# A change to a kernel

A Trainium2 kernel in Tile. Each change is traced through the code before it is run; then its result is given, and at the end why.

## The inputs

From the reference program:

~~~python
D_MODEL = 1024
BATCH = 1
SEQ = 512
DEPTH = 1
CHUNK = 128
RET_HEADS = 4
RET_DK = 128
RET_DV = 256
RET_QK_W = RET_HEADS * RET_DK
RET_V_W = RET_HEADS * RET_DV
SGU_GROUPS = 4
SGU_W = 1024
SGU_GW = SGU_W // SGU_GROUPS
D_FF = 2816
CONV_W = 3
ROPE_BASE = 10000.0
EPS = 1e-6
IN_SPLITS = (RET_QK_W, RET_QK_W, RET_V_W, RET_V_W, SGU_W, SGU_W, D_MODEL, D_MODEL)
IN_W = sum(IN_SPLITS)
kernel_name = "hybrid_retention_sgu_convffn_block"
_drawn_inputs = setup_inputs
def setup_inputs(seed: int = 0) -> dict:
    key = jax.random.key(seed)
    ks = jax.random.split(key, 20)
    f32 = jnp.float32
    nrm = lambda k, shape, s: jax.random.normal(k, shape, f32) * s
    gamma0 = 1.0 - 2.0 ** (-5.0 - np.arange(RET_HEADS, dtype=np.float32))
    logit0 = jnp.asarray(np.log(gamma0) - np.log1p(-gamma0), f32)
    return {
        "x": nrm(ks[0], (BATCH, SEQ, D_MODEL), 1.0),
        "g_pre_mix": 1.0 + nrm(ks[1], (D_MODEL,), 0.05),
        "w_in": nrm(ks[2], (D_MODEL, IN_W), D_MODEL ** -0.5),
        "ret_decay_logit": logit0[None, :] + nrm(ks[3], (2, RET_HEADS), 0.1),
        "sgu_ln_g": 1.0 + nrm(ks[4], (SGU_W,), 0.05),
        "sgu_ln_b": nrm(ks[5], (SGU_W,), 0.02),
        "w_spatial": nrm(ks[6], (SGU_GROUPS, CHUNK, CHUNK), CHUNK ** -0.5),
        "b_spatial": nrm(ks[7], (SGU_GROUPS, CHUNK), 0.02),
        "w_ret_o": nrm(ks[8], (RET_V_W, D_MODEL), RET_V_W ** -0.5),
        "w_sgu_o": nrm(ks[9], (SGU_W, D_MODEL), SGU_W ** -0.5),
        "w_out": nrm(ks[10], (D_MODEL, D_MODEL), D_MODEL ** -0.5),
        "g_post_mix": 1.0 + nrm(ks[11], (D_MODEL,), 0.05),
        "g_pre_ffn": 1.0 + nrm(ks[12], (D_MODEL,), 0.05),
        "w_up": nrm(ks[13], (D_MODEL, 2 * D_FF), D_MODEL ** -0.5),
        "conv_w": nrm(ks[14], (CONV_W, 2 * D_FF), CONV_W ** -0.5),
        "conv_b": nrm(ks[15], (2 * D_FF,), 0.02),
        "w_down": nrm(ks[16], (D_FF, D_MODEL), D_FF ** -0.5),
        "g_post_ffn": 1.0 + nrm(ks[17], (D_MODEL,), 0.05),
    }
def setup_inputs(seed=0):
    import zlib
    import numpy as np
    out = dict(_drawn_inputs(seed))
    spreads = {}
    factors = {'sgu_ln_b': 4.193, 'b_spatial': 4.633, 'conv_b': 3.396}
    for name, (base, spread) in spreads.items():
        noise = np.random.default_rng([zlib.crc32(name.encode()), seed]).standard_normal(out[name].shape)
        drawn = base * np.exp(spread * noise) if base else spread * noise
        out[name] = __import__('jax').numpy.asarray(drawn.astype(out[name].dtype))
    for name, factor in factors.items():
        out[name] = (out[name] * factor).astype(out[name].dtype)
    return out
~~~

## The kernel

This version passes the check below. Parts that the changes do not touch are left out, as marked.

~~~python
from contextlib import ExitStack
import numpy as np
import concourse.bass as bass
import concourse.tile as tile
from concourse import mybir
from concourse.masks import make_identity
from concourse._compat import with_exitstack
F32 = mybir.dt.float32
F32R = mybir.dt.float32r
AF = mybir.ActivationFunctionType
ALU = mybir.AluOpType
P = 128
D = 1024
S = 512
NT = S // P
KD = D // P
DFF = 2816
NF = DFF // P
H = 4
DK = 128
DV = 256
EPS = 1e-6
NW = 146
SV0, U0, GATE0, GATE1 = 24, 32, 40, 72
UW = 4
LOOK = 4
NBLK = 66
WARM = 17
RES_OUT = 6
DOWN0 = NW - NF
DP = 9
WHOLE = NF - 2 * DP
EAGER = 8
UP0 = DOWN0 - 2 * NF
EARLY = 4
QK = (4, 0, 5, 1, 6, 2, 7, 3)
COUPLES = [(i, i + 1) for i in range(4, 22, 2)]
PRE, FFNG, LNG, LNB = 0, 8, 16, 24
CW, CB = 32, 32 + 3 * 2 * NF
DEC = CB + 2 * NF
NPAR = DEC + 8
@with_exitstack
def tile_block(ctx: ExitStack, tc, xT, x, wall, par, cs, wsp, bsp, gpost, gffn, out):
    nc = tc.nc
    sb = ctx.enter_context(tc.tile_pool(name="sb", bufs=1))
    pp = ctx.enter_context(tc.tile_pool(name="pp", bufs=8, space=bass.MemoryType.PSUM))
    dp_ = ctx.enter_context(tc.tile_pool(name="dp", bufs=1, space=bass.MemoryType.DRAM))
    uid = [0]
    def nm(s):
        uid[0] += 1
        return f"{s}_{uid[0]}"
    def blk(dt=F32, n="blk", shape=(P, S)):
        return sb.tile(list(shape), dt, tag="blk", bufs=NBLK, name=nm(n))
    pads = {"hi192": 16, "lo64": 32}
    def pad(n):
        if n in pads:
            const("pad_" + n, [P, pads.pop(n)])
    def hi192(n, dt=F32R):
        pad("hi192")
        return sb.tile([P, S], dt, tag="hi192", bufs=5, name=nm(n))
    def lo64(n, dt=F32R):
        pad("lo64")
        return sb.tile([P, S], dt, tag="lo64", bufs=5, name=nm(n))
    def tmp(n="tmp", shape=(P, S)):
        return sb.tile(list(shape), F32, tag="tmp", bufs=6, name=nm(n))
    def halves(n):
        return [blk(n=n), blk(n=n)]
    def small(n, w, bufs=2):
        return sb.tile([P, w], F32, tag=n, bufs=bufs, name=nm(n))
    def ps(shape=(P, S)):
        return pp.tile(list(shape), F32, tag="ps", name=nm("ps"))
    def const(n, shape):
        return sb.tile(list(shape), F32, tag=n, bufs=1, name=n)
    def copy(o, i):
        return nc.scalar.activation(out=o, in_=i, func=AF.Copy)
    def two(t):
        return t.rearrange("p (n c) -> p n c", n=2)
    def turns(t, f=None):
        v_ = t.rearrange("p (n c) -> p c n", n=2)
        return v_ if f is None else v_[:, f, :]
    def in_turn(o):
        return o.rearrange("p (c n) -> p n c", n=2)
    def as32(t):
        return t.bitcast(F32)
    low = [None]
    def split(hi, lo, src):
        copy(hi, src)
        low[0] = nc.vector.tensor_sub(lo, src, as32(hi)).ins
    RES1 = NW - 22 - 44
    RES0 = RES1 - RES_OUT
    FORMS = ("B11", "B21", "T1", "T2", "T3", "T4", "B22")
    units = []
    i = 0
    while i < NW:
        pair = [(f, i) for f in FORMS]
        if i == SV0:
# ... lines 97 to 99 left out
            i = U0
        elif U0 + UW <= i < GATE0:
            units += pair
            i += 2
        elif GATE0 <= i < GATE1:
            units += pair[:4] + [("blk", i + 2)] + pair[4:] + [("blk", i + 3)]
            i += 4
        elif i == UP0 + 2 * COUPLES[0][0]:
            for a, b in COUPLES:
                pair = [(f, UP0 + 2 * a) for f in FORMS]
                units += pair[:4] + [("blk", UP0 + 2 * b)] + pair[4:] + [("blk", UP0 + 2 * b + 1)]
            i = UP0 + 2 * COUPLES[-1][1] + 2
        elif i == DOWN0:
            for _ in range(2):
                pairs = [[("q", i + j), ("t", i + j)] for j in range(DP)]
# ... lines 115 to 121 left out
    v = nc.vector
    w_ready, w_pos, w_held, w_raw = {}, [0, 0], [0], {}
    def raw_tile():
        return sb.tile([P, 1024], F32, tag="raw", bufs=4, name=nm("raw"))
    AT_64, AT_192 = 16, 48
    def slot(n, at=0, w=1024):
        return sb.tile([P, 1088], F32R, tag="w4", bufs=9, name=nm(n))[:, at : at + w]
    def w_block(i):
        raw = raw01[i] if i < 2 else raw_tile()
        resident = RES0 <= i < RES1
        if i > 1:
            nc.sync.dma_start(raw, wall[i])
        if resident:
            hi, lo = [], []
            for c in range(2):
                h_, l_ = blk(F32R, "wh"), blk(F32R, "wl")
                split(h_, l_, raw[:, c * S : (c + 1) * S])
                hi.append(h_)
                lo.append(l_)
        else:
            at = AT_192 if i >= DOWN0 else AT_64 if UP0 <= i < UP0 + EARLY else 0
            hi, lo = slot("wh", at), slot("wl", at)
            if i < 2:
                first_blocks(i, hi, lo, raw)
            else:
                with behind():
                    split(hi, lo, raw)
        return hi, lo
    def w_form(form, i):
        if form == "B11":
            a, b = raw_tile(), raw_tile()
            nc.sync.dma_start(a, wall[i])
            nc.sync.dma_start(b, wall[i + 1])
            w_raw["B11"], w_raw["B12"] = a[:, :S], a[:, S:]
            w_raw["B22"], w_raw["B21"] = b[:, :S], b[:, S:]
        elif form == "T1":
            t = raw_tile()
            w_raw["T1"], w_raw["T2"], w_raw["T3"], w_raw["T4"] = t[:, :S], t[:, S:], w_raw["B12"], t[:, S:]
            nc.vector.tensor_add(w_raw["T1"], w_raw["B11"], w_raw["B12"])
            if i < UP0:
                nc.vector.tensor_add(w_raw["T3"], w_raw["B12"], w_raw["B22"])
            else:
                nc.gpsimd.dma_start(w_raw["T3"], wall[i + 1, :, :S], accum_op=ALU.add)
            eng = nc.vector if i < GATE0 or i >= UP0 else nc.gpsimd
            eng.tensor_tensor(out=w_raw["T2"], in0=w_raw["T1"], in1=w_raw["B22"], op=ALU.add)
        elif form == "T4":
            eng = nc.vector if i < GATE0 or i >= UP0 else nc.gpsimd
            eng.tensor_tensor(out=w_raw["T4"], in0=w_raw["T2"], in1=w_raw["B21"], op=ALU.add)
        w = slot("wf", 0, 1088)
        lo, hi = w[:, AT_64 : AT_64 + S], w[:, S + AT_192 : 2 * S + AT_192]
        split(hi, lo, w_raw[form])
        return hi, lo
    def w_down(form, i):
        if form == "q":
            raw = w_raw["q"] = raw_tile()
            nc.sync.dma_start(raw, wall[i])
            raw = raw[:, : 3 * 256]
        else:
            b, raw = w_raw["q"], raw_tile()
            two = "p (n c) -> p n c"
            nc.vector.tensor_tensor(
                out=raw[:, :512].rearrange(two, n=2), in0=b[:, :512].rearrange(two, n=2),
                in1=b[:, None, 768:].to_broadcast([P, 2, 256]), op=ALU.add,
            )
            nc.vector.tensor_add(raw[:, 512:768], raw[:, :256], b[:, 256:512])
            nc.vector.tensor_add(raw[:, 768:], raw[:, 512:768], b[:, 512:768])
        w = 768 if form == "q" else 1024
        at = 0 if form == "q" and (i - DOWN0) % (DP + WHOLE // 2) < 2 else AT_192
        hi, lo = slot("dh", at, w), slot("dl", at, w)
        split(hi, lo, raw)
        return hi, lo
    s_sum, s_22 = {}, {}
    def w_sv(form, kp):
        def load(n):
            raw = raw_tile()
            nc.sync.dma_start(raw, wall[SV0 + 2 * n + kp])
            return raw
        def add(raw):
            for i in range(2):
                v.tensor_add(s_sum[kp][i], s_sum[kp][i], raw[:, i * S : (i + 1) * S])
        hi, lo = slot("sh"), slot("sl")
        if form == "s11":
            s_sum[kp] = halves("sb")
            for i in range(2):
                nc.sync.dma_start(s_sum[kp][i], wall[SV0 + kp, :, i * S : (i + 1) * S])
        elif form == "sT1":
            add(load(2))
        elif form == "sT2":
            s_22[kp] = load(3)
            add(s_22[kp])
        elif form == "s22":
            split(hi, lo, s_22[kp])
        elif form == "sT3":
            raw = load(2)
            nc.gpsimd.dma_start(raw, wall[SV0 + 6 + kp], accum_op=ALU.add)
            split(hi, lo, raw)
        elif form == "s21":
            split(hi, lo, load(1))
            for i in range(2):
                f = slice(i * S, (i + 1) * S)
                nc.gpsimd.dma_start(s_sum[kp][i], wall[SV0 + 2 + kp, :, f], accum_op=ALU.add)
        if form in ("s11", "sT1", "sT2", "sT4"):
            for i in range(2):
                f = slice(i * S, (i + 1) * S)
                split(hi[:, f], lo[:, f], s_sum[kp][i])
        return hi, lo
    def w_unit(u):
        return w_block(u[1]) if u[0] == "blk" else (w_down if u[0] in "qt" else w_sv if u[0][0] == "s" else w_form)(*u)
    def w_size(u):
        return 2 if u[0] in ("blk", "q", "t") or u[0][0] == "s" else 1
    def w_get(look=LOOK):
        i = w_pos[0]
        w_pos[0] += 1
        room = 2 * look + (2 if w_size(units[i]) == 2 else 0)
        n = sum(w_size(u) for u in units[i : w_pos[1]])
        while w_pos[1] < len(units) and (w_pos[1] <= i or n + w_size(units[w_pos[1]]) <= max(room, 9 if look == LOOK else 0)):
            u = units[w_pos[1]]
            w_ready[w_pos[1]] = w_unit(u)
            w_pos[1] += 1
            n += w_size(u)
        return w_ready.pop(i)
    def mm3(o, ah, al, bh, bl, start, stop, skip=False):
        nc.tensor.matmul(o, ah, bh, start=start, stop=False, skip_group_check=skip)
        nc.tensor.matmul(o, ah, bl, start=False, stop=False, skip_group_check=skip)
        nc.tensor.matmul(o, al, bh, start=False, stop=stop, skip_group_check=skip)
# ... lines 247 to 251 left out
    PIECES = slice(0, P), slice(P, S), slice(S, 2 * S)
    HALVES = slice(0, S), slice(S, 2 * S)
    for wp in PIECES[:2]:
        nc.scalar.dma_start(raw01[0][:, wp], wall[0, :, wp])
    nc.sync.dma_start(x01[0][:, T0], xT[0, :, T0])
    nc.sync.dma_start(part[:, : PRE + KD], par[:, : PRE + KD])
    nc.sync.dma_start(x01[0][:, T1], xT[0, :, T1])
    nc.sync.dma_start(raw01[0][:, PIECES[2]], wall[0, :, PIECES[2]])
    nc.sync.dma_start(x01[1], xT[1])
    for f in HALVES:
        nc.sync.dma_start(raw01[1][:, f], wall[1, :, f])
    nc.sync.dma_start(part[:, PRE + KD :], par[:, PRE + KD :])
    wact = const("wact", [P, 16])
    copy(wact, nc.const_aps.tensor(0.0, (P, 16), F32))
    warm = nc.const_aps.tensor(1.0, (P, 2 * P), mybir.dt.bfloat16)
    def col(i):
        return part[:, i : i + 1]
    xh, xl, xg = [], [], {}
    def x_piece(k, t, f):
        return two(t[:, 2 * f.start : 2 * f.stop]) if k == 0 else two(t)[:, :, f]
    def x_high(k, t, f=slice(0, 256)):
        return nc.scalar.activation(out=two(xh[k])[:, :, f], in_=x_piece(k, t, f), func=AF.Copy, scale=col(PRE + k))
    def load_x(k):
        xh.append(blk(F32R, "xh"))
        xl.append(blk(F32R, "xl"))
        if k < 2:
            return x01[k]
        t = tmp("xT")
        nc.sync.dma_start(t, xT[k])
        with behind():
            x_high(k, t)
        return t
    def x_low(k, t, f=slice(0, 256)):
        return nc.vector.scalar_tensor_tensor(
            out=two(xl[k])[:, :, f], in0=x_piece(k, t, f), scalar=col(PRE + k), in1=as32(two(xh[k])[:, :, f]),
            op0=ALU.mult, op1=ALU.subtract,
        )
    lasts = []
    def behind():
        both = ExitStack()
        for ins in lasts:
            both.enter_context(tc.issue_after(ins))
        return both
    def first_blocks(i, hi, lo, raw):
        last = {}
        def w_high(f, eng=copy):
            return eng(hi[:, f], raw[:, f])
        def w_low(f):
            return nc.vector.tensor_sub(lo[:, f], raw[:, f], as32(hi[:, f]))
# ... lines 301 to 311 left out
    def x_scaled(k, t):
        xg[k] = blk(n="xg")
        o = xg[k]
        if k == 0:
            o = o.rearrange("p (n s c) -> p s n c", n=2, s=2)
            t = t.rearrange("p (s n c) -> p s n c", n=2, s=2)
        nc.scalar.activation(out=o, in_=t, func=AF.Copy, scale=col(PRE + k))
# ... lines 319 to 321 left out
    for _ in range(WARM):
        nc.tensor.matmul(qk[7][:, 0 : 2 * P], warm[:, 0:P], warm, start=True, stop=True)
    xts = []
    for k in range(KD):
# ... lines 326 to 332 left out
        if k == 2:
            copy(hold[:, 0:16], as32(xl[1])[:, 0:16])
        wh, wl = w_get(1 if k < 4 else LOOK if k < KD - 1 else 2)
        if k == 0:
            for half in range(2):
                for f in (X0, X1) if half == 0 else (slice(0, 256),):
                    for a, b in ((wh, xh), (wl, xh), (wh, xl)):
                        for m in range(4 * half, 4 * half + 4):
                            nc.tensor.matmul(
                                qk[m][:, 2 * f.start : 2 * f.stop], a[:, m * P : (m + 1) * P], turns(b[0], f),
                                start=a is wh and b is xh and f.start == 0, stop=False, skip_group_check=True,
                            )
            continue
        if k > 1 and (k - 2) % 4 < 2:
            x_scaled(k - 2, xts[k - 2])
        for m in QK if k == KD - 1 else range(8):
# ... lines 349 to 351 left out
    def x_forms(k, a=None, b=None, forms=forms):
        a, b = a or xg[k], b or xg[k + 4]
        s_ = blk(n="xs")
        nc.vector.tensor_sub(s_[:, T0], a[:, T1], b[:, T1])
        nc.vector.tensor_sub(s_[:, T1], s_[:, T0], a[:, T0])
        nc.vector.tensor_sub(a[:, T0], a[:, T0], a[:, T1])
        nc.vector.tensor_add(a[:, T1], b[:, T0], s_[:, T1])
        for names, s_ in (("S1", "S2"), s_), (("S3", "S4"), a):
            h_, l_ = blk(F32R, "sh"), blk(F32R, "sl")
            split(h_, l_, s_)
            for n, t in zip(names, (T0, T1)):
                forms[n].append((h_[:, t], l_[:, t]))
# ... lines 364 to 366 left out
    nhalf = const("nhalf", [P, 16])
    nc.gpsimd.memset(nhalf, -0.5)
    def rsqrt(o, v, scale, w):
        t = small("rs", 16, 4)
        nc.gpsimd.tensor_scalar(
            out=t[:, :w], in0=v, scalar1=scale, scalar2=EPS, op0=ALU.mult, op1=ALU.add
        )
        nc.gpsimd.tensor_tensor(out=o, in0=t[:, :w], in1=nhalf[:, :w], op=ALU.pow)
    ss = const("ss", [P, 16])
    for t in range(NT):
# ... lines 377 to 393 left out
    nc.scalar.activation(out=la, in_=la, func=AF.Exp)
    v.tensor_scalar(out=lb, in0=la, scalar1=2.0, scalar2=None, op0=ALU.add)
    v.reciprocal(out=lb, in_=lb)
    v.tensor_mul(la, la, lb)
    v.tensor_mul(lb, la, la)
    v.tensor_scalar(out=lc, in0=lb, scalar1=1.0 / 21, scalar2=None, op0=ALU.mult)
    for c in range(19, 1, -2):
        v.scalar_tensor_tensor(
            out=lc, in0=lc, scalar=1.0 / c, in1=lb, op0=ALU.add, op1=ALU.mult
        )
    v.scalar_tensor_tensor(out=lc, in0=lc, scalar=1.0, in1=la, op0=ALU.add, op1=ALU.mult)
    with behind():
        v.tensor_scalar(out=lg, in0=lgt, scalar1=0.0, scalar2=None, op0=ALU.min)
    v.scalar_tensor_tensor(
        out=lg, in0=lc, scalar=-2.0, in1=lg, op0=ALU.mult, op1=ALU.add
    )
    v.tensor_scalar(out=lg[:, 4:8], in0=lg[:, 4:8], scalar1=-1.0, scalar2=None, op0=ALU.mult)
    def iota(o, pattern, base, mult):
        nc.gpsimd.iota(
            o, pattern=pattern, base=base, channel_multiplier=mult,
            allow_small_or_imprecise_dtypes=True,
        )
# ... lines 416 to 433 left out
    for i, m in enumerate(QK):
# ... lines 435 to 437 left out
        else:
            copied = copy(two(raw[m]), in_turn(qk[m])).ins
    for i, m in enumerate(QK):
        swapped[m] = blk(n="swap")
        for a, b in ((0, 64), (64, 0)):
            nc.gpsimd.dma_start(swapped[m][a : a + 64], raw[m][b : b + 64])
    rb = ps()
    for t in range(NT):
# ... lines 446 to 453 left out
    with tc.issue_after(copied):
        spread = copy(rbc, rb).ins
    copy(wst[:, 0:1], rbc[:, 0:1])
    v.tensor_mul(cosr, cosr, rbc)
    lasts[:] = spread, v.tensor_mul(sinr, sinr, rbc).ins
    def power(o, e, g):
        nc.scalar.activation(out=o, in_=e, func=AF.Exp, scale=lg[:, g : g + 1])
    def decays(h):
        w, o = near[:, (2 + h % 2) * P : (3 + h % 2) * P], tmp("dec")
        v.tensor_scalar(out=w, in0=near[:, :P], scalar1=lg[:, h : h + 1], scalar2=None, op0=ALU.mult)
        v.scalar_tensor_tensor(
            out=w, in0=near[:, P : 2 * P], scalar=lg[:, 4 + h : 5 + h], in1=w, op0=ALU.mult, op1=ALU.add
        )
        q = o.rearrange("p (q n) -> p q n", q=4)
        for i in (0, 3):
            nc.scalar.activation(out=q[:, i], in_=w, func=AF.Exp)
        power(q[:, 1], dist[:, 2 * P : 3 * P], h)
        power(q[:, 2], dist[:, :P], 4 + h)
        return o
    def rotary(m):
        a, b = blk(n="rot"), swapped[m]
        v.tensor_mul(a, raw[m], cosr)
        v.tensor_mul(b, b, sinr)
        v.tensor_add(a, a, b)
        return a
    def four(t):
        return t.rearrange("p (i n c) -> p i n c", i=2, n=2)
    def four_in_turn(o):
        return o.rearrange("p (i c n) -> p i n c", i=2, n=2)
    def parts(src, n, held=True):
        h_, l_ = (hi192(n), lo64(n)) if held else (blk(F32R, n), blk(F32R, n))
        split(h_, l_, src)
        return h_, l_
    def parts_in_turn(src, n):
        h_, l_ = blk(F32R, n), blk(F32R, n)
        split(four(h_), four(l_), four_in_turn(src))
        return h_, l_
    hd = {}
    def prep(h):
        k = rotary(4 + h)
        kp = parts(k, "k")
        q = rotary(h)
        qp = parts_in_turn(q, "q")
        xi = tmp("xi")
        for i, g in enumerate((4 + h, h)):
            power(xi[:, i * 256 : (i + 1) * 256], xe[:, i * 256 : (i + 1) * 256], g)
        v.tensor_mul(q, q, xi)
        hd[h] = [qp, kp, parts(q, "qx"), k]
    def k_rows(h):
        k = hd[h][3]
        p = ps()
        for t in range(NT):
            nc.tensor.transpose(p[:, t * P : (t + 1) * P], k[:, t * P : (t + 1) * P], ident)
        kt = tmp("kt")
        v.tensor_mul(
            kt.rearrange("p (t d) -> p t d", t=NT),
            p.rearrange("p (t d) -> p t d", t=NT),
            zt[:, h, :, None].to_broadcast([P, NT, P]),
        )
        hd[h][3] = parts(kt, "kz")
# ... lines 514 to 528 left out
    def v_evac(acc, nh):
        for t in range(NT):
            h_, l_ = blk(F32R, "vh"), blk(F32R, "vl")
            nc.scalar.activation(out=h_, in_=acc[t], func=AF.Copy, scale=rstd[:, t : t + 1])
            v.scalar_tensor_tensor(
                out=l_, in0=acc[t], scalar=rstd[:, t : t + 1], in1=as32(h_),
                op0=ALU.mult, op1=ALU.subtract,
            )
            vh[t, nh], vl[t, nh] = h_, l_
# ... lines 538 to 563 left out
    def states(h):
        nh, e = h // 2, slice((h % 2) * DV, (h % 2 + 1) * DV)
        kh, kl = hd[h][3]
        s = ps()
        for d in range(2):
            for i in range(2):
                t = 2 * d + i
                c = slice(t * P, (t + 1) * P)
                mm3(s[:, d * DV : (d + 1) * DV], kh[:, c], kl[:, c], turns(vh[t, nh][:, e]), turns(vl[t, nh][:, e]),
                    i == 0, i == 1)
        return parts_in_turn(s, "st")
# ... lines 575 to 602 left out
    def shift(o, r):
        nc.gpsimd.tensor_tensor(out=o, in0=o, in1=r, op=ALU.mult)
    def scaled_to(t, r, o):
        nc.scalar.activation(out=t, in_=t, func=AF.Identity, scale=r, bias=o)
    def normed(h):
        nh, e = h // 2, slice((h % 2) * DV, (h % 2 + 1) * DV)
        for n in range(NT):
            scaled_to(o_sb[n, nh][:, e], orstd[:, h, n : n + 1], oshift[:, h, n : n + 1])
# ... lines 611 to 617 left out
        held = {}
# ... lines 619 to 632 left out
        def x_(k0, t):
            return lambda k: (xh[k0 + k][:, t], xl[k0 + k][:, t])
        def s_(n):
            return lambda k: forms[n][k]
        def save(n, bank, t0, nh):
            held[n] = [blk(n="sv") for _ in range(2)]
            for t in range(2):
                svz[t0 + t, nh] = held[n][t]
                saved[n] = copy(held[n][t], bank[t]).ins
        def gelu(t, nh, src):
            z = svz[t, nh]
            nc.scalar.activation(out=z, in_=src, func=AF.Gelu_apprx_tanh, scale=rstd[:, t : t + 1])
        def finish(n, bank, t0, nh, sub):
            for t in range(2):
                a, b = (bank[t], held[n][t]) if sub != "held" else (held[n][t], bank[t])
                (v.tensor_sub if sub else v.tensor_add)(held[n][t], a, b)
                gelu(t0 + t, nh, held[n][t])
# ... lines 650 to 657 left out
        for _ in zip(product(b2, s_("S4"), False, True), product(b0, s_("S3"), False, False)):
# ... lines 659 to 669 left out
    def sv_stats(ts):
        for t in ts:
            for nh in range(2):
                v.bn_stats(out=sst[:, t, nh, :], in_=svz[t, nh])
            v.bn_aggr(out=smv[:, t, :], in_=sst[:, t].rearrange("p a b -> p (a b)"))
    def sv_scale():
        v.tensor_scalar(out=sshift, in0=smv[:, :, 0], scalar1=-1.0, scalar2=None, op0=ALU.mult)
        rsqrt(srstd, smv[:, :, 1], 1.0, NT)
        shift(sshift, srstd)
    def sv_norm(q, ts=range(NT)):
        for t in ts:
            scaled_to(svz[t, q], srstd[:, t : t + 1], sshift[:, t : t + 1])
    ogh, ogl = [], []
    def transposed(src, hi, lo, fs=range(4)):
        for f in fs:
            p = ps()
            for t in range(NT):
                nc.tensor.transpose(p[:, t * P : (t + 1) * P], src[t][:, f * P : (f + 1) * P], ident)
            h_, l_ = blk(F32R, "gh"), blk(F32R, "gl")
            split(h_, l_, p)
            hi.append(h_)
            lo.append(l_)
    gate = []
    def g_evac(acc, nh):
        for t in range(NT):
            g = blk(n="g") if nh else tmp("g")
            nc.scalar.activation(out=g, in_=acc[t], func=AF.Silu, scale=rstd[:, t : t + 1])
            if nh:
                gate.append(g)
            else:
                v.tensor_mul(o_sb[t, 0], o_sb[t, 0], g)
    def row_sums():
        rw = ps()
        for n, w in enumerate(wst_parts):
            i = nc.tensor.matmul(rw, ones, w, start=n == 0, stop=n == 1)
        copy(rws, rw)
        return i.ins
    def more_forms(n):
        for k in (n, n + 4):
            t = tmp("xT")
            nc.gpsimd.dma_start(t, xT[k])
            x_scaled(k, t)
        x_forms(n)
# ... lines 713 to 740 left out
    for n, _ in enumerate(gen):
# ... lines 742 to 749 left out
    def f_block(ah, al, n, between=None):
        wh, wl = w_get()
        o = ps()
        for k in range(n):
            if between and k == n // 2:
                between()
            c = slice(k * P, (k + 1) * P)
            mm3(o, wh[:, c], wl[:, c], turns(ah[k]), turns(al[k]), k == 0, k == n - 1)
        return o
    class Pair:
        def __init__(self, func, alloc, a=None, scale=None):
            self.func, self.t, self.scale = func, [alloc(), alloc()], scale
            self.h, self.l, self.forms = a or (xh, xl, forms)
            self.b = [ps() for _ in range(3)]
            self.two = in_turn if a is None else two
        def product(self, b, act, first, w=None):
            wh, wl = w or w_get()
            o = self.b[b][:, T0]
            for k in range(4):
                c = slice(k * P, (k + 1) * P)
                h_, l_ = act(k)
                for n, (w_, a_) in enumerate(((wh, h_), (wh, l_), (wl, h_))):
                    self.last = nc.tensor.matmul(
                        o, w_[:, c], a_, start=first and k == n == 0, stop=k == 3 and n == 2,
                        skip_group_check=True,
                    )
            return self.two(o)
        def x(self, first, t):
            if self.h is xh:
                return lambda k: (turns(self.h[first + k][:, t]), turns(self.l[first + k][:, t]))
            f = slice(t.start // 2, t.stop // 2)
            return lambda k: (turns(self.h[first + k], f), turns(self.l[first + k], f))
        def s(self, n):
            return lambda k: [turns(i) for i in self.forms[n][k]]
        def part1(self):
            c0, c1 = self.t
            def second():
                o = self.product(1, self.x(4, T0), True)
                self.sum = v.tensor_add(two(c0[:, T0]), o, two(c0[:, T0])).ins
            o = self.product(0, self.x(0, T0), True)
            copy(two(c0[:, T0]), o)
            second()
            self.product(2, self.s("S1"), True)
            o = self.product(0, self.s("S2"), False)
            self.copied = copy(two(c1[:, T0]), o).ins
            if self.scale is not None:
                v.tensor_mul(c0[:, T0], c0[:, T0], self.scale[:, T0])
        def part2(self):
            c0, c1 = self.t
            o = self.product(0, self.s("S3"), False)
            copy(two(c1[:, T1]), o)
            v.tensor_sub(two(c1[:, T1]), self.two(self.b[2][:, T0]), two(c1[:, T1]))
            self.w = w_get(), w_get()
        def part3(self):
            c0, c1 = self.t
            o = self.product(0, self.x(4, T1), False, self.w[0])
            if self.scale is None:
                copy(two(c0[:, T1]), o)
            else:
                v.tensor_mul(two(c0[:, T1]), o, two(self.scale[:, T1]))
                nc.scalar.activation(out=c0, in_=c0, func=self.func)
            o = self.product(2, self.s("S4"), False, self.w[1])
            v.tensor_sub(two(c1[:, T0]), o, two(c1[:, T0]))
            if self.scale is not None:
                v.tensor_mul(c1, c1, self.scale)
                nc.scalar.activation(out=c1, in_=c1, func=self.func)
    bst = lo64("bst", F32)
    nc.gpsimd.dma_start(bst, bsp.rearrange("g p -> (g p)")[None, :].to_broadcast([P, S]))
    uT, late = [], None
    U_HOMES = [lambda: lo64("u", F32), lambda: hi192("u", F32)] + [lambda: blk(n="u")] * 2 + [lambda: hi192("u", F32)] * 4
# ... lines 820 to 845 left out
    def mix(j):
        gs = slice((j // 2) * P, (j // 2 + 1) * P)
        add = tmp("add", (P, P))
        v.scalar_tensor_tensor(
            out=add, in0=rws[:, gs], scalar=col(LNB + j), in1=bst[:, gs],
            op0=ALU.mult, op1=ALU.add,
        )
        o = ps()
# ... lines 854 to 862 left out
        v.scalar_tensor_tensor(
            out=m.rearrange("p (t q) -> p t q", t=NT),
            in0=o.rearrange("p (t q) -> p t q", t=NT),
            scalar=col(LNG + j),
            in1=add[:, None, :].to_broadcast([P, NT, P]),
            op0=ALU.mult,
            op1=ALU.add,
        )
        v.tensor_mul(uT[j], m, uT[j])
# ... lines 872 to 875 left out
    def gated_pair(ah, al, late=None):
        p = Pair(AF.Sigmoid, lambda: tmp("sig"), None, rbc)
        with tc.issue_after(late.last.ins) if late else ExitStack():
            p.part1()
        if late:
            with tc.issue_after(p.last.ins):
                late.part3()
        o = [f_block(ah, al, KD)]
        p.part2()
        o.append(f_block(ah, al, KD, p.part3))
        return zip(o, p.t)
# ... lines 887 to 895 left out
    for j in range(KD // 2):
        for i, (o, t) in enumerate(gated_pair(yh, yl)):
            v.tensor_mul(two(t), in_turn(o), two(t))
            nc.gpsimd.tensor_tensor(out=t, in0=t, in1=r[2 * j + i], op=ALU.add)
            h_, l_ = blk(F32R, "mh"), blk(F32R, "ml")
            split(h_, l_, t)
            mh.append(h_)
            ml.append(l_)
    def bcast(src, n):
        t = halves(n)
        for i in range(2):
            nc.gpsimd.dma_start(t[i], src[None, i * S : (i + 1) * S].to_broadcast([P, S]))
        return t
    class Down:
        def __init__(self, ah, al, nk, res):
            self.a, self.nk, self.res = (ah, al), nk, res
            self.acc = [[ps(), ps()] for _ in range(NT)]
            for k in range(nk - res):
                wh, wl = w_get()
                for t in range(NT):
                    for n in range(2):
                        f = slice(n * S, (n + 1) * S)
                        self.mms(t, k, n, wh[:, f], wl[:, f])
            self.held = [w_get() for _ in range(res)]
        def mms(self, t, k, n, bh, bl):
            c = slice(t * P, (t + 1) * P)
            ah, al = self.a[0][k][:, c], self.a[1][k][:, c]
            o = self.acc[t][n]
            nc.tensor.matmul(o, ah, turns(bh), start=k == 0, stop=False)
            nc.tensor.matmul(o, ah, turns(bl), start=False, stop=False)
            nc.tensor.matmul(o, al, turns(bh), start=False, stop=k == self.nk - 1)
        def finish(self, t, n):
            for i, (wh, wl) in enumerate(self.held):
                self.mms(t, self.nk - self.res + i, n, wh[n], wl[n])
            return self.acc[t][n]
    def mean_square(q, i, p):
        j = tmp("junk")
        return nc.scalar.activation(out=j, in_=p, func=AF.Square, scale=D ** -0.5, accum_out=q[:, i : i + 1]).ins
    def row_scale(q):
        s_, o = small("qs", 1, 4), small("qr", 1, 4)
        v.scalar_tensor_tensor(
            out=s_, in0=q[:, 0:1], scalar=EPS, in1=q[:, 1:2], op0=ALU.add, op1=ALU.add
        )
        nc.gpsimd.tensor_tensor(out=o, in0=s_, in1=nhalf[:, 0:1], op=ALU.pow)
        return o
    gpm = bcast(gpost, "gpm")
    h2h, h2l = [], []
    h2forms = {n: [] for n in ("S1", "S2", "S3", "S4")}
    x1 = [[dp_.tile([P, S], F32, tag=f"x1_{t}{n}", name=f"x1_{t}{n}") for n in range(2)] for t in range(NT)]
# ... lines 945 to 947 left out
    def norms(t, acc):
# ... lines 949 to 956 left out
        for n in range(2):
# ... lines 958 to 962 left out
            last = mean_square(q, n, xt[n])
            nc.gpsimd.dma_start(x1[t][n], xt[n])
        return (xt, q), squared, last
    def scaled(xt, q):
        sc, zs = row_scale(q), []
        for n in range(2):
            z = tmp("xn")
            v.tensor_scalar(
                out=z, in0=xt[n], scalar1=sc, scalar2=None, op0=ALU.mult
            )
            zs.append(z)
        return zs
# ... lines 975 to 993 left out
    def h2_rows(t, pf):
        for k in range(KD):
            if t == 0 and k % 2 == 0:
                h2.append(halves("h2"))
            half, at = (T0, T1)[k % 2], (t % 2) * 64
            nc.scalar.activation(
                out=two(h2[k // 2][t // 2][:, half])[:, :, at : at + 64], in_=in_turn(pf[k]), func=AF.Copy, scale=col(FFNG + k)
            )
    early_w, early_o = [], []
    def early(e, q, ks=range(KD)):
        if q == ks[0] == 0:
            early_w.append(w_get(1))
            early_o.append(ps())
        wh, wl = early_w[e]
        f, half = slice(q * 256, (q + 1) * 256), slice(q * P, (q + 1) * P)
        for k in ks:
            c = slice(k * P, (k + 1) * P)
            mm3(early_o[e][:, f], wh[:, c], wl[:, c], turns(h2h[k], half), turns(h2l[k], half), k == 0, k == KD - 1)
# ... lines 1012 to 1030 left out
        rows2, _, _ = turn(2, zs[2])
    for e in range(1, EARLY):
        early(e, 0, range(KD if e < EARLY - 1 else half))
    rows3, last3, _ = turn(3, zs[3])
# ... lines 1035 to 1041 left out
    def conv(o, m):
        c = tmp("cv")
        nc.scalar.activation(
            out=c, in_=o, func=AF.Identity, scale=col(CW + 3 * m + 1), bias=col(CB + m)
        )
        v.scalar_tensor_tensor(
            out=c[:, 1:S], in0=o[:, 0 : S - 1], scalar=col(CW + 3 * m), in1=c[:, 1:S],
            op0=ALU.mult, op1=ALU.add,
        )
        v.scalar_tensor_tensor(
            out=c[:, 0 : S - 1], in0=o[:, 1:S], scalar=col(CW + 3 * m + 2), in1=c[:, 0 : S - 1],
            op0=ALU.mult, op1=ALU.add,
        )
        return c
    def gated(ca, cb):
        nc.scalar.activation(out=ca, in_=ca, func=AF.Gelu_apprx_tanh)
        gp.append(blk(n="gp") if len(gp) < 2 * DP else (hi192, lo64)[len(gp) % 2]("gp", F32))
        v.tensor_mul(gp[-1], ca, cb)
    def two_parts(t, split=split):
        h_, l_ = blk(F32R, "fh"), blk(F32R, "fl")
        split(h_, l_, t)
        return h_, l_
    def split_added(hi, lo, src):
        copy(hi, src)
        nc.scalar.activation(out=lo, in_=as32(hi), func=AF.Copy, scale=-1.0)
        nc.gpsimd.dma_start(lo, src, accum_op=ALU.add)
    firsts = []
    def down_forms(j):
        a, b = gp[2 * j], gp[2 * j + 1]
        if j > 1:
            first = blk(F32R, "fa")
            first = first[:, T0], first[:, T1]
        else:
            if j == 0:
                firsts.extend((hi192("fa"), lo64("fa")))
            first = [t[:, (T0, T1)[j]] for t in firsts]
        split(*first, a[:, T0])
        s_ = blk(n="fs")
        v.tensor_sub(s_[:, T0], a[:, T1], b[:, T1])
        v.tensor_sub(s_[:, T1], s_[:, T0], a[:, T0])
        v.tensor_sub(a[:, T0], a[:, T0], a[:, T1])
        v.tensor_add(a[:, T1], b[:, T0], s_[:, T1])
        apart = split_added if j < EAGER else split
        sh, sl = two_parts(s_, apart)
        forms_ = dict(zip(("A11", "S1", "S2"), (first, (sh[:, T0], sl[:, T0]), (sh[:, T1], sl[:, T1]))))
        if j > 1:
            for (h_, l_), n in ((two_parts(b, apart), ("A12", "A22")), (two_parts(a, apart), ("S3", "S4"))):
                forms_.update((n, (h_[:, t], l_[:, t])) for n, t in zip(n, (T0, T1)))
        else:
            for (h_, l_), parts_ in (
                ((hi192("fh"), lo64("fl")), (("A12", b, T0), ("S4", a, T1))),
                ((blk(F32R, "fh"), blk(F32R, "fl")), (("S3", a, T0), ("A22", b, T1))),
            ):
                for (n, src, t), to in zip(parts_, (T0, T1)):
                    forms_[n] = h_[:, to], l_[:, to]
                    apart(*forms_[n], src[:, t])
        dforms.append(forms_)
    def tile_done(i, o):
        gated(*(conv(t, 2 * i + s_) for s_, t in enumerate(o)))
        if i in (7, 9, 11, 13, 17, NF - 1):
            down_forms(len(dforms))
    def h2_forms(k):
        (a0, a1), (b0, b1) = h2[k // 2], h2[k // 2 + 2]
        s1, s2 = blk(n="xs"), blk(n="xs")
        v.tensor_sub(s1, a1, b1)
        v.tensor_sub(s2, s1, a0)
        v.tensor_sub(a0, a0, a1)
        v.tensor_add(b0, b0, s2)
        for n, s_ in (("S1", s1), ("S2", s2), ("S3", a0), ("S4", b0)):
            h_, l_ = blk(F32R, "sh"), blk(F32R, "sl")
            split(h_, l_, s_)
            h2forms[n] += [(h_[:, t], l_[:, t]) for t in (T0, T1)]
    couples = dict(COUPLES)
    i = 0
    while i < NF:
        if i in couples:
            p = Pair(None, lambda: tmp("c"), (h2h, h2l, h2forms))
            p.part1()
            o = [f_block(h2h, h2l, KD)]
            p.part2()
            o.append(f_block(h2h, h2l, KD, p.part3))
            tile_done(i, p.t)
            tile_done(i + 1, o)
            i += 2
        else:
            o = []
            for e in (2 * i, 2 * i + 1):
                o.append(early_o[e] if e < EARLY else f_block(h2h, h2l, KD))
            tile_done(i, o)
            for k in {0: (0,), 1: (2,)}.get(i, ()):
                h2_forms(k)
            i += 1
    UNITS = (("q", 0, "A11"), ("q", 2, "A12"), ("q", 1, "S4"), ("t", 0, "S1"), ("t", 2, "S2"), ("t", 1, "S3"), ("t", 3, "A22"))
    M1, M2, M3, M5, M6, M7, M4, M8 = range(8)
    whole = []
    def products(m, j, steps={}, look=LOOK, ahead=None):
        for n, (unit, at, act) in enumerate(UNITS):
            if n in (0, 3):
                with tc.issue_after(ahead) if ahead else ExitStack():
                    wh, wl = w_get(look)
            if j == 0:
                m[n] = ps()
            f = slice(at * 256, (at + 1) * 256)
            ah, al = dforms[j][act]
            for t in range(2):
                c = slice(t * P, (t + 1) * P)
                o = m[n][:, t * 256 : (t + 1) * 256]
                for i, (a_, w_) in enumerate(((ah, wh), (ah, wl), (al, wh))):
                    nc.tensor.matmul(
                        o, a_[:, c], turns(w_[:, f]), start=j == t == i == 0,
                        stop=j == DP - 1 and i == 2 and n not in (M2, M3, M4), skip_group_check=True,
                    )
            steps.get(n, lambda: None)()
    def add_whole(m, t, gs, ws, last=False):
        c = slice(t * P, (t + 1) * P)
        for n, b in enumerate(((M2, M3), (M4, M8))[t // 2]):
            o = m[b][:, (t % 2) * 256 : (t % 2 + 1) * 256]
            for g, (wh, wl) in zip(gs, ws):
                for k in range(2):
                    f = slice(k * S + n * 256, k * S + (n + 1) * 256)
                    ah, al = whole[2 * g + k]
                    for i, (a_, w_) in enumerate(((ah, wh), (ah, wl), (al, wh))):
                        nc.tensor.matmul(
                            o, a_[:, c], turns(w_[:, f]), start=b == M8 and t == 2 and g == k == i == 0,
                            stop=last and g == gs[-1] and k == 1 and i == 2, skip_group_check=True,
                        )
    m = {}
    m[M8] = ps()
    late = list(range(len(dforms), DP))
    c11, c12, c21, c22 = c4 = hi192("c", F32), lo64("c", F32), blk(n="c"), blk(n="c")
    e1, e3, uu, yy = tmp("e1"), tmp("e3"), tmp("uu"), tmp("yy")
    def after6():
        v.tensor_add(uu, m[M6], e1)
        v.tensor_sub(c12, m[M5], uu)
        v.tensor_add(c12, c12, e3)
    freed = []
    def after7():
        v.tensor_add(e1, m[M7], uu)
        freed.append(v.tensor_sub(yy, m[M5], e1).ins)
        v.tensor_add(c22, c22, yy)
    steps = {
        M1: lambda: copy(e1, m[M1]),
        M2: lambda: v.tensor_add(c11, m[M2], e1),
        M3: lambda: copy(e3, m[M3]),
        M6: after6, M7: after7,
        M4: lambda: v.tensor_add(c21, m[M4], e1),
    }
    for j in range(DP):
        if j < WHOLE:
            whole.append(two_parts(gp[2 * DP + j]))
        if j in (1, 2, 4):
            down_forms(late.pop(0))
        products(m, j, *((steps, LOOK - 1) if j == DP - 1 else ()))
        if j in (3, 5):
            w = w_get()
            for t in range(NT):
                add_whole(m, t, [j // 2 - 1], [w], j == 5)
            if j == 5:
                copy(c22, m[M8])
    gpf = []
    qn = [small("q", 4, 4) for _ in range(NT)]
    zg = []
    def first_share(t):
        zg.append(blk(n="zg"))
        for i in range(2):
            src = c4[2 * (t // 2) + i][:, (t % 2) * 256 : (t % 2 + 1) * 256]
            j = tmp("junk")
            nc.scalar.activation(out=j[:, :256], in_=src, func=AF.Square, scale=D ** -0.5, accum_out=qn[t][:, 2 + i : 3 + i])
            with tc.issue_after(low[0]):
                v.tensor_mul(zg[t][:, i * 256 : (i + 1) * 256], src, gpf[0][:, i * 256 : (i + 1) * 256])
        v.tensor_add(qn[t][:, 0:1], qn[t][:, 2:3], qn[t][:, 3:4])
    m, ww = {}, []
    e1, uu, xx, yy = (blk(n="e") for _ in range(4))
    ahead = []
    def token(t):
        if not ww:
            ww.extend([w_get(), w_get()])
        xt = halves("x1")
        for n in range(2):
            nc.sync.dma_start(xt[n], x1[t][n])
        add_whole(m, t, (0, 1), ww, True)
        z, zs_ = blk(n="z"), blk(n="zs")
        last, ahead[:] = list(ahead), []
        banks = (((M2, e1), (M3, xx)), ((M4, uu), (M8, yy)))[t // 2]
# ... lines 1226 to 1228 left out
        def sums(i):
            b, e = banks[i]
            f = halves_[t % 2]
            pin(v.tensor_add(z[:, halves_[i]], m[b][:, f], e[:, f]))
            j = tmp("junk")
            nc.scalar.activation(
                out=j[:, :256], in_=z[:, halves_[i]], func=AF.Square, scale=D ** -0.5, accum_out=qn[t][:, 2 + i : 3 + i]
            )
        def weighted(i):
            pin(v.tensor_mul(zs_[:, halves_[i]], z[:, halves_[i]], gpf[1][:, halves_[i]]))
        def first_sum():
            pin(v.scalar_tensor_tensor(
                out=qn[t][:, 0:1], in0=qn[t][:, 2:3], scalar=EPS, in1=qn[t][:, 0:1], op0=ALU.add, op1=ALU.add
            ))
        sc, s_2 = small("qr", 1, 4), small("qs", 1, 4)
        def scale():
            pin(v.tensor_add(s_2, qn[t][:, 0:1], qn[t][:, 3:4]))
            nc.gpsimd.tensor_tensor(out=sc, in0=s_2, in1=nhalf[:, 0:1], op=ALU.pow)
        sums(0)
        if t == NT - 1:
# ... lines 1249 to 1255 left out
        else:
            weighted(0)
            first_sum()
            if end:
                rows(*last, (0,), pin)
            sums(1)
            if last:
                rows(*last, (1,) if end else (0,), pin)
            scale()
            weighted(1)
            if last and not end:
                rows(*last, (1,))
        ahead[:] = t, xt, zs_, sc
    def rows(t, xt, zs_, sc, which, pin=lambda i: i):
        zt = (zg[t], zs_)
        for i, (a, b) in enumerate(((0, 512), (512, 768), (768, 1024)) if t == NT - 1 else ((0, 512), (512, 1024))):
            if a // S in which:
                f = slice(a % S, a % S + b - a)
                o = zt[a // S][:, f]
                pin(v.scalar_tensor_tensor(
                    out=o, in0=o, scalar=sc, in1=xt[a // S][:, f], op0=ALU.mult, op1=ALU.add
                ))
                (nc.sync, nc.scalar)[i % 2].dma_start(out[t, :, a:b], o)
    def after6():
        v.tensor_add(uu, m[M6], e1)
        v.tensor_sub(xx, m[M5], uu)
        token(0)
    def after7():
        v.tensor_add(uu, m[M7], uu)
        v.tensor_sub(yy, m[M5], uu)
    steps = {M1: lambda: copy(e1, m[M1]), M6: after6, M7: after7}
    for j in range(DP):
        products(m, j, steps if j == DP - 1 else {}, LOOK - (j == 0), freed[0] if j == 1 else None)
        if j == 0:
            gpf.extend((hi192("gpf", F32), lo64("gpf", F32)))
            for i in range(2):
                nc.gpsimd.dma_start(gpf[i], gffn[None, i * S : (i + 1) * S].to_broadcast([P, S]))
        if 1 < j < 2 + NT:
            first_share(j - 2)
    m[M8] = ps()
    for t in (2, 1, 3):
        token(t)
    rows(*ahead, (0, 1))
def _parts(a, n, w):
    k = a.shape[0] // P
    return a.reshape(k, P, n, w).transpose(2, 1, 0, 3).reshape(n, P, k * w)
def _rows(a):
    return a.reshape(a.shape[0] // P, P, a.shape[1])
def _turns(a, n=256):
    return a.reshape(*a.shape[:-1], -1, n, 2).swapaxes(-1, -2)
def _first(a):
    f = a[:1].reshape(1, P, 2, 2, P).swapaxes(2, 3).reshape(1, P, S)
    return np.concatenate([f, a[1:]])
def _pairs(a):
    return _turns(a.reshape(4, 2, P, S).transpose(0, 2, 1, 3)).reshape(4, P, 2 * S)
def _inter(a, b):
    return np.stack([a, b], 1).reshape(2 * a.shape[0], *a.shape[1:])
def _two(a):
    b = _parts(a, 8, P).reshape(4, 2, P, 2, S)
    return np.stack([
        np.concatenate([b[:, 0, :, 0], b[:, 1, :, 0]], -1), np.concatenate([b[:, 1, :, 1], b[:, 0, :, 1]], -1),
    ], 1)
def _up(a):
    for i, _ in COUPLES:
        b, c = a[2 * i].reshape(P, 2, S), a[2 * i + 1].reshape(P, 2, S)
        a[2 * i : 2 * i + 2] = np.stack([
            np.concatenate([b[:, 0], c[:, 0]], -1), np.concatenate([c[:, 1], b[:, 1]], -1),
        ])
    return a
def _gates(a, w):
    return np.concatenate([_two(a), _parts(w, 8, P).reshape(4, 2, P, 1024)], 1).reshape(16, P, 1024)
def _quads(a):
    b = a.reshape(DP, 2, P, 2, 256)
    return np.concatenate([b[:, 0, :, 0], b[:, 1, :, 1], b[:, 1, :, 0], b[:, 0, :, 1]], -1)
def _down(a):
    r = 2 * DP * P
    return np.concatenate([
        p for n in range(2) for c in [a[:, n * S : (n + 1) * S]]
        for p in (_quads(c[:r]), c[r:].reshape(WHOLE // 2, 2, P, S).transpose(0, 2, 1, 3).reshape(-1, P, 1024))
    ])
def _cols(a):
    return np.ascontiguousarray(a.reshape(-1, P).T)
def _rope():
    half = DK // 2
    inv = (1.0 / (np.float32(10000.0) ** (np.arange(half, dtype=np.float32) / np.float32(half)))).astype(np.float32)
    ang = (np.arange(S, dtype=np.float32)[None, :] * inv[:, None]).astype(np.float32).astype(np.float64)
    c, s = np.cos(ang), np.sin(ang)
    return np.stack([np.concatenate([c, c]), np.concatenate([-s, s])]).astype(np.float32)
def kernel(**inputs):
# ... lines 1345 to 1350 left out
    up = i["w_up"]
    wall = np.concatenate([
        _rows(np.concatenate([q, k], 1)),
        _pairs(vv[:, :S]), _pairs(vv[:, S:]),
# ... lines 1355 to 1359 left out
        _turns(_rows(i["w_out"]).reshape(KD, P, 2, S)).reshape(KD, P, D),
        _up(_inter(_parts(up[:, :DFF], NF, P), _parts(up[:, DFF:], NF, P))),
        _down(_turns(i["w_down"], P).reshape(DFF, D)),
    ])
    assert wall.shape == (NW, P, 1024)
    cw = i["conv_w"].reshape(3, 2, NF, P).transpose(3, 2, 1, 0).reshape(P, -1)
    cb = i["conv_b"].reshape(2, NF, P).transpose(2, 1, 0).reshape(P, -1)
    par = np.concatenate([
        _cols(i["g_pre_mix"]), _cols(i["g_pre_ffn"]), _cols(i["sgu_ln_g"]), _cols(i["sgu_ln_b"]), cw, cb,
        np.broadcast_to(i["ret_decay_logit"].reshape(1, 8), (P, 8)),
    ], 1)
    arrays = {
        "xT": _first(x.T.reshape(KD, P, S)),
        "x": x.reshape(NT, P, D),
        "wall": wall,
        "par": par,
        "cs": _rope(),
# ... lines 1377 to 1383 left out
    args = [
        nc.dram_tensor(n, a.shape, mybir.dt.from_np(a.dtype), kind="ExternalInput").ap()
        for n, a in arrays.items()
    ]
    o = nc.dram_tensor("out", (NT, P, D), F32, kind="ExternalOutput").ap()
# ... lines 1389 to 1393 left out
~~~

## The check

Each version is built for the chip and then run in the instruction-level simulator with its race detector on. The run must end, and the outputs must be finite and agree with the reference within bounds. A version can fail by a data race, a semaphore race, a deadlock, NaN or inf, wrong values, a read of memory that it has not written, or a refusal by the build. The simulator fills memory that was never written with NaN and refuses most reads of bytes that still belong to an earlier tile. Tile gives a tile its slot at its first write; tiles of one tag take their slots in the order in which the code first writes them, while other ready work may be reordered; a deadlock over slots is found when the kernel is built. The race detector takes semaphore waits and drains, with what follows from them, as order. Queue order serves between TensorE's matmuls and transposes, except in the row-tile case below; on another engine it does not order a compute instruction's write after an earlier compute instruction's read, whatever the distance. It also counts as data races, when nothing orders them, two engines on one PSUM bank and 32-partition quadrant, reads included; two matmuls from different row tiles of one tiling mode into one bank and quadrant; and two Pool instructions in which different Q7 cores both read or both write the same 16 partitions, the cores being counted from each operand's start partition. A wait on an engine's compute instruction covers its earlier compute instructions. Most reads of SBUF or PSUM bytes last written under another tensor's name are refused, padding included.

## Change 1, to the kernel above

~~~diff
--- before.py
+++ after.py
@@ -35,6 +35,7 @@
 EARLY = 4
 QK = (4, 0, 5, 1, 6, 2, 7, 3)
 COUPLES = [(i, i + 1) for i in range(4, 22, 2)]
+T4_ADDED = [UP0 + 2 * i for i, _ in COUPLES[:2]]
 PRE, FFNG, LNG, LNB = 0, 8, 16, 24
 CW, CB = 32, 32 + 3 * 2 * NF
 DEC = CB + 2 * NF
@@ -164,12 +165,14 @@
                 nc.gpsimd.dma_start(w_raw["T3"], wall[i + 1, :, :S], accum_op=ALU.add)
             eng = nc.vector if i < GATE0 or i >= UP0 else nc.gpsimd
             eng.tensor_tensor(out=w_raw["T2"], in0=w_raw["T1"], in1=w_raw["B22"], op=ALU.add)
-        elif form == "T4":
+        elif form == "T4" and i not in T4_ADDED:
             eng = nc.vector if i < GATE0 or i >= UP0 else nc.gpsimd
             eng.tensor_tensor(out=w_raw["T4"], in0=w_raw["T2"], in1=w_raw["B21"], op=ALU.add)
         w = slot("wf", 0, 1088)
         lo, hi = w[:, AT_64 : AT_64 + S], w[:, S + AT_192 : 2 * S + AT_192]
         split(hi, lo, w_raw[form])
+        if form == "T2" and i in T4_ADDED:
+            nc.gpsimd.dma_start(w_raw["T4"], wall[i + 1, :, S:], accum_op=ALU.add)
         return hi, lo
     def w_down(form, i):
         if form == "q":
@@ -1098,7 +1101,7 @@
         dforms.append(forms_)
     def tile_done(i, o):
         gated(*(conv(t, 2 * i + s_) for s_, t in enumerate(o)))
-        if i in (7, 9, 11, 13, 17, NF - 1):
+        if i in (7, 9, 11, 13, 17):
             down_forms(len(dforms))
     def h2_forms(k):
         (a0, a1), (b0, b1) = h2[k // 2], h2[k // 2 + 2]
@@ -1189,7 +1192,7 @@
     for j in range(DP):
         if j < WHOLE:
             whole.append(two_parts(gp[2 * DP + j]))
-        if j in (1, 2, 4):
+        if j in (0, 2, 4, 6):
             down_forms(late.pop(0))
         products(m, j, *((steps, LOOK - 1) if j == DP - 1 else ()))
         if j in (3, 5):
@@ -1289,6 +1292,7 @@
         if j == 0:
             gpf.extend((hi192("gpf", F32), lo64("gpf", F32)))
             for i in range(2):
+                copy(gpf[i][:, 0:1], c12[:, 0:1])
                 nc.gpsimd.dma_start(gpf[i], gffn[None, i * S : (i + 1) * S].to_broadcast([P, S]))
         if 1 < j < 2 + NT:
             first_share(j - 2)
~~~

### Trace

1. The hunks, in order.
- a: `T4_ADDED`. NW=146, NF=22, DOWN0=124, UP0=80; COUPLES[:2]=(4,5),(6,7) give [88, 92].
- b: the T4 add is skipped for i=88, 92. After the T2 split, a GpSimd accumulating DMA adds `wall[i + 1, :, S:]` into `w_raw["T4"]` (tag raw, bufs 4).
- c: `tile_done` drops `NF - 1`; five `down_forms` calls remain in the up loop.
- d: late forms are built at j=0,2,4,6; tag blk (66 slots), lists gp and dforms.
- e: a ScalarE copy from `c12[:, 0:1]` into `gpf[i][:, 0:1]` precedes each broadcast DMA; tags hi192 and lo64, 5 slots each.

2. Hunks a and b, values. Units carry `(f, UP0 + 2 * a)`, so 88 and 92 match. `w_raw["T2"]` and `w_raw["T4"]` are both `t[:, S:]`. `b` holds `wall[i + 1]` and B21 is `b[:, S:]`, so the DMA adds the same numbers: T4=T2+B21. B22 is `b[:, :S]`; T3 accumulates only into `a[:, S:]`.

3. Hunk b, order. Can the accumulate overtake the T2 split? `split(hi, lo, w_raw[form])` reads `t[:, S:]` on ScalarE and VectorE and is traced before the DMA writes it, so Tile attaches semaphore waits on both readers. The T4 split is traced afterwards and waits on the DMA's completion. The Trainium skill, DMA: Bandwidth & Descriptors, ties accumulation to GpSimd and warns that an accumulate beside another access of the same bytes loses writes. The T1 split touches only `t[:, :S]`. Both sides are fp32, so nothing is cast. Unit order is B11, B21, T1, T2, blk, T3, T4; the blk unit takes a fourth raw tile and leaves `w_raw` alone. a, b, t and that tile fit 4 slots, and b's T4 read disappears.

4. Hunks c and d, counts. Calls at i=7,9,11,13,17 build forms 0–4; form 4 needs gp[8], gp[9], present by 17. `late = list(range(len(dforms), DP))` is [5,6,7,8]: four pops for j=0,2,4,6. Form 5 exists at j=0 (needed at 5), 6 at j=2, 7 at j=4, and 8 at j=6 (needed at 8). `down_forms` appends in order, so the indices agree. All use `split_added` below EAGER=8; form 8 uses `split`.

5. Hunk d, blk slots. Each form with j>1 keeps 7 tiles through both passes and frees 2 gp tiles. Forms 0 and 1 keep 4 blk tiles each.
- All nine forms: 8+49=57. `whole` adds 8, `zg` up to 4, c21 and c22 add 2. That gives 71, more than 66.
- Resolution: `whole[0..3]` live to the token calls, but second-pass `products` at j releases form j. c21 is first written at j=8 of pass one, c22 at j=5. End of pass one: 57+8+2=67, still one over.
- Recount of forms 0 and 1: `sh, sl` (2) plus one blk pair (2) is 4 each, so that term stands. `whole` has WHOLE=4 entries of two tiles, 8. The 67 stands on the printed lines, for the passing code too. The body of `products` shows `first = blk(F32R, "fa")` holds both parts of A11, so a form is 1+2+2+2=7. The one-slot gap is not resolved from the printed lines.

6. Correction to step 5. COUPLES[-1]=(20,21) and gp has 22 entries, 18 of them blk. `add_whole` loops `for g, (wh, wl) in zip(gs, ws)` with `whole[2 * g + k]`, four entries, so 8 holds. For j≤1 the `else` branch takes one hi192/lo64 pair and one blk pair, which confirms 4. The sum is independent of the diff, since both versions end pass one with identical tiles alive; it cannot decide this change. The difference lies in timing. Form 8 now transiently holds gp[16], gp[17] and `fs` at j=6, after `copy(c22, m[M8])` at j=5 has taken a slot. Previously it ran at j=4, with c22 unwritten. Form 8's peak therefore needs one slot more: 50 (forms 0–7) + 8 + c22 = 59. Then gp a, b, `first` and `fs` give 63, and sh, sl give 65. `fs` frees (64), b's parts give 66, b frees (65), and a's parts give 67. Earlier, without c22, this peak was exactly 66, the value of NBLK. One release is needed, and none comes before pass two, which follows `products` at j=8, which needs form 8.

7. Does step 5's 67 contradict this? `two_parts` allocates h_ and l_; both are written while src lives. After form 8: 57+8 plus c22 is 66 and c21 is 67 at M4 of j=8. c21's write waits, while pass two's `products` at j=0 can free form 0's tiles, provided PSUM banks and weights arrive. So the passing 67 resolves by waiting. Form 8's last part has no such escape: S3 and S4 are read in pass one, and TensorE matmuls run in program order.

8. Hunk e. c12 is written in `after6`; the copy is SBUF to SBUF fp32. The DMA's overwrite gets a wait on the copy from Tile, so gpf ends correct.

9. Weighing. Steps 2–4 and 8 close. Step 6 shows 67 live blk tiles against 66, with the freeing work downstream of the blocked write; token's lines are partly left out. The forecast is a slot deadlock found at build.

Verdict before the run: it deadlocks (chance of passing: 22 in 100).

### Result

The version deadlocked.

~~~text
DeadlockException: Deadlock detected!
Tile fl_1347_7936 (needed by I-7938, InstTensorTensor from kernel.py::89) is waiting for a slot of tag 'blk' of pool 'sb' (bufs=66); all of that tag's slots are held by c_1254_7377, fa_1081_6259, fa_1118_6492, fa_1184_6935, fa_1261_7386, fa_1292_7536, fa_1317_7729, fa_1340_7919, fh_1010_5790, fh_1014_5797, fh_1046_6028, fh_1050_6035, fh_1083_6267, fh_1085_6272, fh_1087_6277, fh_1120_6500, fh_1122_6505, fh_1124_6510, fh_1186_6943, fh_1188_6948, fh_1190_6953, fh_1259_7382, fh_1263_7394, fh_1265_7399, fh_1267_7404, fh_1282_7472, fh_1290_7532, fh_1294_7544, fh_1296_7549, fh_1298_7554, fh_1306_7613 [cut]
Tile ps_1380_8152 (needed by I-8153, InstMatmult from kernel.py::1153) is waiting for a slot of tag 'ps' of pool 'pp' (bufs=8); all of that tag's slots are held by ps_1274_7429, ps_1278_7444, ps_1279_7451, ps_1280_7458, ps_1281_7465, ps_1374_8125, ps_1375_8132, ps_1376_8139.
Tile dl_1379_8149 (needed by I-8151, InstTensorTensor from kernel.py::89) is waiting for a slot of tag 'w4' of pool 'sb' (bufs=9); all of that tag's slots are held by dh_1349_7941, dh_1352_7967, dh_1358_8023, dh_1372_8121, dh_1378_8148, dl_1350_7942, dl_1353_7968, dl_1359_8024, dl_1373_8122.
If the tiles on a line above must be live at the same time, raise bufs= for their tag or give some of them another tag.
  line 1393, in kernel: with tile.TileContext(nc) as tc:
~~~

## Trying a fix

Step 6 found it: fl_1347_7936 is form 8's last low part, the 67th tile against bufs=66, and c_1254_7377 (c22, written at j=5) is listed as a holder. The ps and w4 lines follow. Form 8 must be written before `copy(c22, m[M8])`; building it at j=5 does that.

~~~diff
--- before.py
+++ after.py
@@ -1193,5 +1193,5 @@
         if j < WHOLE:
             whole.append(two_parts(gp[2 * DP + j]))
-        if j in (0, 2, 4, 6):
+        if j in (0, 2, 4, 5):
             down_forms(late.pop(0))
         products(m, j, *((steps, LOOK - 1) if j == DP - 1 else ()))
~~~

Forms 0 to 7 and `whole` hold 58 blk tiles; form 8 peaks at 66 without c22 and leaves 65, so c22 makes 66. c21 can wait for form 0's release in pass two, which needs only the seven banks other than M4's. Form 8 still precedes j=8. The peak has no slack, and the deadlock at build had kept the accumulating DMA and the c12 copy from being run. Both look ordered, so a pass is likely. Chance of passing: 88 in 100.

The patched version passed the check.

The run confirms that the order (0, 2, 4, 5) builds and that the rest of the change passes beside it; the patched version was not run on a chip. The patch cures the fault. It gives up one trip of form 8's delay. The forecast's "needs only the seven banks" overstates: form 0's `sh, sl` are last read in the fifth product. Copying c22 at j=6, after form 8 is built, likely serves too, but was not run.

## Why change 1 failed

The rule is the message's and the check's: tag `blk` has `bufs=66`, and a tile takes its slot at its first write, in code order. In the kernel before the change form 8 was built at j=4, ahead of `copy(c22, m[M8])`, and so peaked at exactly 66. The circular wait is in the allocation itself, and the cure leaves no spare slot.

On a chip. The build stops while the instructions are being ordered, so no program exists and nothing reaches a chip.

The trace in hindsight. Step 6 decided it: its count at form 8 holds.

Step 6's "pass two, which follows `products` at j=8" is likely false: `ps_1374` to `ps_1376` appear to be pass two's first three banks, already taken. Those products read form 0's hi192/lo64 tiles and free no blk slot. Step 7's appeal to "program order" therefore likely misses the block: the fourth product lacks a bank.

Step 5 places `first = blk(F32R, "fa")` in `products`, but the line is in `down_forms`; its count of 7 holds. Step 5's 67 with c21 stands in the patched version too; that it resolves by waiting, as step 7 says, agrees with the pass but was not run separately. Steps 2, 3 and 8 cover lines that the patched version keeps.

To carry over. When a call that allocates tiles of a nearly full tag moves to a later loop trip, recount its transient peak including long-lived tiles first written in between. If it exceeds `bufs`, check whether the nearest release comes after work that waits on the blocked tile, or needs a PSUM bank or a slot of another tag that such work holds.
